# A change to a kernel

A Trainium2 kernel in raw Bass. Each change is traced through the code before it is run; then its result is given, and at the end why.

## The inputs

From the reference program:

~~~python
D_MODEL = 1024
BATCH = 1
SEQ = 128
DEPTH = 2
DEC_BATCH = 1
DEC_SEQ = 256
PAST_LEN = 128
GRID_W = 64
CHUNK = 128
QBLOCK = 128
WINDOW = 128
ROPE_THETA = 10000.0
EPS = 1e-6
NEG_INF = -1e30
A_WIDTH = 512
A_GROUPS = 4
A_GDIM = A_WIDTH // A_GROUPS
B_HEADS = 8
B_KV_HEADS = 2
B_GROUP = B_HEADS // B_KV_HEADS
B_HEAD_DIM = 64
B_WIDTH = B_HEADS * B_HEAD_DIM
B_SCALE = B_HEAD_DIM ** -0.5
EVEN_IN = 2 * A_WIDTH + B_WIDTH + 2 * B_KV_HEADS * B_HEAD_DIM
EVEN_SPLIT = (A_WIDTH, 2 * A_WIDTH, 2 * A_WIDTH + B_WIDTH, 2 * A_WIDTH + B_WIDTH + B_KV_HEADS * B_HEAD_DIM)
C_HEADS = 16
C_Q_LORA = 384
C_KV_LORA = 256
C_NOPE = 64
C_ROPE = 32
C_QK = C_NOPE + C_ROPE
C_V = 64
C_SCALE = C_QK ** -0.5
ODD_IN = C_Q_LORA + C_KV_LORA + C_ROPE
N_GROUPS = 4
EXPERTS_PER_GROUP = 8
N_EXPERTS = N_GROUPS * EXPERTS_PER_GROUP
TOP_K = 2
D_EXPERT = 256
kernel_name = "hybrid_diffusion_prefix_trunk_step"
f32 = jnp.float32
~~~

The reference program's inputs, by name, type and shape:

~~~text
x_prompt: float32 [1, 128, 1024]
x_sample: float32 [1, 256, 1024]
cache_l0_k: float32 [1, 128, 2, 64]
cache_l0_v: float32 [1, 128, 2, 64]
cache_l1_ckv: float32 [1, 128, 256]
cache_l1_kpe: float32 [1, 128, 32]
c: float32 [1, 1024]
c_ctx: float32 [1024]
l0_g_norm1: float32 [1024]
l0_g_norm2: float32 [1024]
l0_w_ada: float32 [1024, 6144]
l0_b_ada: float32 [6144]
l0_w_in: float32 [1024, 1792]
l0_g_vnorm: float32 [512]
l0_w_s: float32 [4, 128, 128]
l0_b_s: float32 [4, 128]
l0_g_q: float32 [64]
l0_g_k: float32 [64]
l0_sink: float32 [8]
l0_w_o: float32 [1024, 1024]
l0_w_rg: float32 [1024, 4]
l0_b_rg: float32 [4]
l0_w_re: float32 [1024, 32]
l0_b_re: float32 [32]
l0_w1: float32 [32, 1024, 256]
l0_w3: float32 [32, 1024, 256]
l0_w2: float32 [32, 256, 1024]
l1_g_norm1: float32 [1024]
l1_g_norm2: float32 [1024]
l1_w_ada: float32 [1024, 6144]
l1_b_ada: float32 [6144]
l1_w_in: float32 [1024, 672]
l1_g_qa: float32 [384]
l1_w_uq: float32 [384, 1536]
l1_g_kva: float32 [256]
l1_w_ukv: float32 [256, 2048]
l1_g_q: float32 [96]
l1_g_k: float32 [96]
l1_w_o: float32 [1024, 1024]
l1_w_rg: float32 [1024, 4]
l1_b_rg: float32 [4]
l1_w_re: float32 [1024, 32]
l1_b_re: float32 [32]
l1_w1: float32 [32, 1024, 256]
l1_w3: float32 [32, 1024, 256]
l1_w2: float32 [32, 256, 1024]
~~~

## The kernel

This version passes the check below. Parts that the changes do not touch are left out, as marked.

~~~python
import math
from contextlib import ExitStack
import numpy as np
import concourse.bass as bass
from concourse import mybir
P = 128
D = 1024
KD = D // P
NT = 3
N_LAYERS = 2
EPS = 1e-6
NEG = -1e30
A_WIDTH = 512
A_GROUPS = 4
# ... lines 15 to 20 left out
QK = 96
# ... lines 22 to 26 left out
NG = 4
EPG = 8
NE = NG * EPG
DE = 256
SLOTS = 64
MAX_BLOCKS = NT * P // SLOTS
OVER = (2 * NT * P) // (SLOTS + 1)
NB = NE + 1 + OVER
RING = 12
SLOT = 2048
U_ADA = ((0, 12, 24), (32, 40))
U_FIRST = ((0, 1, 2, 3), (5, 6, 7, 8))
U_WIN_UV = (4, 9, 10, 11)
U_WIN_QK = (20, 21, 22, 23)
U_WO = (48, 144)
U_MOE = (52, 148)
# ... lines 43 to 60 stand in the diff
    return unit + 1 if unit < U_MOE[0] else unit + 1 - MOE_UNITS
C_ID, C_TRI, C_SEL, C_MASK, C_R0, C_R1, C_IOTA, C_PRI, C_PRI4 = (
    0, 128, 256, 512, 768, 1024, 1152, 1217, 1249)
C_TOK, C_ROW, C_CAND, C_HOME, C_ROWHI, C_PARTS, C_N = 1253, 1256, 1259, 1291, 1323, 1326, 1335
NOWHERE = 2048
RESULT_ROWS = 2 * NT * P
PAIRS = NE // 2
HOME = (HEAD - 1) // 2 + (HEAD - 1) % 2 * PAIRS
# ... lines 69 to 73 left out
PARAM_N = sum(n for _, n in PARAM_COLUMNS)
# ... lines 75 to 109 left out
def shape_constants():
# ... lines 111 to 118 left out
    for col, rot in ((C_R0, HD), (C_R1, ROPE)):
# ... lines 120 to 125 left out
        for t in range(2):
            at = col + t * 2 * rot
# ... lines 128 to 142 left out
SEMS = """cond_in x_in prompt_in con_in late_in rows_in ov_turns_sp ov_turns_pool v_out cache_in ring_full0 ring_full1 ring_full2 ring_full3 ring_full4 ring_full5
 ring_full6 ring_full7 ring_full8 ring_full9 ring_full10 ring_full11 units_used up_done down_done cond_ready
 tiles_cleared rows_cleared ws_in_psum ws_ready m_ready half_ready modT_in_psum mod_ready mod_act mod_dve m_out g1_in ab_in g2_in rms_ready h_ready hT_in_psum hT_act
 hT_dve z_act_done sums_ready gelu_done v_in var_ready var_roots kc_ready roots_ready v_ready qk_ready k_out mixed_in_psum a_ready
 qkT_in_psum qkT_ready kc_in_psum scores_in_psum max_ready probs_ready pT_in_psum pT_act pT_dve
 att_in_psum att_ready catT_in_psum catT_act catT_dve y_in_psum x_updated
 z1_in_psum c_raw_act c_raw_dve c_read c_scales c_roots kv_out l1_out cT_in_psum cT_act cT_dve gains_ready e_in_psum e_squares e_sums e_roots
 q_roots e_act e_dve kqT_in_psum kqT_act kqT_dve exp1_ready probs1_ready prompt_y prompt_x ada_full0 ada_full1 ada_used
 logits_in_psum gexp_in gexp_out eexp_in eexp_out picks_ready rank_in_psum
# ... lines 152 to 158 stand in the diff
    ctx = ExitStack()
    with ctx:
        S = {name: ctx.enter_context(nc.semaphore(name)) for name in SEMS}
        ring_full = [S[f"ring_full{i}"] for i in range(RING)]
        def sb(name, *shape, dt=f32):
            return ctx.enter_context(nc.sbuf_tensor(name, [P, *shape], dt))
        ring = sb("ring", RING, SLOT)
        x = sb("x_tiles", NT, D)
        AB = sb("scale_shift", 4 * D)
# ... lines 168 to 172 left out
        con = sb("constants", C_N)
        ones = sb("ones", P)
        wsT = sb("wsT", A_GROUPS, P)
        par = sb("params", PARAM_N)
# ... lines 177 to 182 left out
        W = sb("scratch", 10 * D)
# ... lines 184 to 195 left out
        ps = ctx.enter_context(nc.psum_tensor("psum", [P, 8, 512], f32))
        ident = con[:, C_ID:C_ID + P]
# ... lines 198 to 200 left out
        def view(tile, at, *shape):
            n = math.prod(shape)
            v = tile[:, at:at + n]
            if len(shape) == 1:
                return v
            names = "abc"[:len(shape)]
            return v.rearrange(f"p ({' '.join(names)}) -> p {' '.join(names)}",
                               **dict(zip(names[1:], shape[1:])))
# ... lines 209 to 213 left out
        def over(ap, axis, shape):
            return ap.unsqueeze(axis).to_broadcast(shape)
# ... lines 216 to 262 left out
        def pair(t, k):
            return view(W, 6144 + (2 * t + k) * D, D) if t < 2 else view(AB, (2 + k) * D, D)
        slotm = view(W, 6400, NT, NB)
        RB = 8704
        picks = view(W, RB, (NT + 1) * NE)
        gexp = view(W, RB + 128, NT, NG)
        ov_numbers = view(W, 10 * D - 6, NT, 2)
        e21 = view(W, RB + 140, NT)
        xT = view(W, 6656, 2, KD, 2 * SLOTS)
        xg = view(AB, 0, 2, D)
        xg_over = W[:, 0:D]
        xT_over = view(AB, 2048, KD, SLOTS)
# ... lines 275 to 286 stand in the diff
        def h_bank(stage, t):
            return H_BANK[stage // 2][t] if stage % 2 else 2 * t
        def cond_of(t):
            return 0 if t == 0 else 1
        MIX0 = [(t, i) for t in range(NT) for i in range(4)]
        def batches(l):
            return [(n, t, i) for n, (t, i) in enumerate(MIX0)]
        MORE_ADA = [range(4 + 2 * n, 6 + 2 * n) if n < 2 else range(6 + n, 7 + n) if n < 10 else () for n in range(len(MIX0))]
# ... lines 295 to 310 left out
        def head_parts(kind, bank):
            width = 2 * NOPE if kind == "kv" else QK
            return ps[:, bank:bank + 2, 0:4 * width].rearrange("p b (h c) -> p b h c", c=width)
        def four(tile):
            return tile.rearrange("p (b h) c -> p b h c", b=2)
        def shift(l, c, k):
            return modT[:, l, (k % 4) * 8 + (k // 4) * 2 + c:(k % 4) * 8 + (k // 4) * 2 + c + 1]
        def scale(l, c, k):
            return modT[:, l, (k % 4) * 8 + (2 + k // 4) * 2 + c:(k % 4) * 8 + (2 + k // 4) * 2 + c + 1]
# ... lines 320 to 335 stand in the diff
                slot = unit % RING
                free(unit)
                dst = ring[:, slot, 0:dst_floats]
                if dims:
                    dst = dst.rearrange("p (k n) -> p k n", k=dims)
                sp.dma_start(dst, src).then_inc(ring_full[slot], 16)
            def load_ada(l, r):
                rows_by_chunk = A[f"l{l}_w_ada"].rearrange("(p k) n -> k p n", k=KD)
                for k in range(KD):
                    load(U_ADA[l][r] + k, SLOT, rows_by_chunk[k, :, r * SLOT:(r + 1) * SLOT])
            def load_wo_unit(l, k):
                load(U_WO[l] + k, 2 * D,
                     A[f"l{l}_w_o"][2 * k * P:(2 * k + 2) * P, :].rearrange("(k p) n -> p k n", p=P), 2)
# ... lines 349 to 354 stand in the diff
                return sp.dma_start(tile, src[:, half * D:(half + 1) * D])
            def load_matrix(l, e, n, tile):
                w = A[f"l{l}_{('w1', 'w3', 'w2')[n]}"]
                if n < 2:
                    src = w[bass.ds(e, 1)].rearrange("e (p k) f -> p (e k f)", k=KD)
                    dst = tile
                else:
# ... lines 362 to 381 stand in the diff
                    if l and (u, n) in ((2, 0), (2, 1)):
                        sp.wait_ge(S["ada_used"], KD)
                    if l and u == 1:
                        sp.wait_ge(S["units_used"], used(U_WO[1] + 3))
                    free(unit)
                    load_expert(l, block_of(u), u, n).then_inc(arrives(u, n), 16)
                sp.wait_ge(S["x_updated"], 6 * l + 3)
                four, five = EARLY
                load_matrix(l, block_of(four), 0, early[four][0][0]).then_inc(S["early_in"], 16)
                sp.wait_ge(S["h_ready"], 3 * (2 * l + 1) + NT)
                load_matrix(l, block_of(four), 1, early[four][1][0]).then_inc(S["early_in"], 16)
# ... lines 393 to 398 stand in the diff
                sp.wait_ge(S["h2_out"], 48 * (l + 1))
                sp.wait_ge(S["gathered"], l * NE + 2)
# ... lines 401 to 409 stand in the diff
                load_matrix(l, mine, 0, early[four][0][0]).then_inc(S["early_in"], 16)
                load_matrix(l, mine, 1, early[four][1][0]).then_inc(S["early_in"], 16)
                sp.wait_ge(S["down_done"], l * NE + four + 1)
                load_matrix(l, mine, 2, early[four][2][0]).then_inc(S["early_in"], 16)
                mine = in_turn(l, block_of(AGAIN[1]))
                sp.wait_ge(S["up_done"], l * NE + five + 1)
                load_matrix(l, mine, 0, early[five][0][0]).then_inc(S["early2_in"], 16)
                load_half(l, mine, 1, 0, early[five][1][0]).then_inc(S["early2_in"], 16)
                load_half(l, mine, 1, 1, early[five][1][1]).then_inc(S["early2_in"], 16)
# ... lines 419 to 430 stand in the diff
                def one(b):
# ... lines 432 to 438 stand in the diff
                        with sp.If(b < count):
                            sp.wait_ge(S[f"ov_free{l}"], b)
                            one(b)
                        sp.end_ifs()
                sp.end_ifs()
            def load_state(l):
                sp.wait_ge(S["up_done"], l * NE + AGAIN[1] + 1)
                for t in range(NT):
                    sp.dma_start(x[:, t, :], X[l][t * P:(t + 1) * P, :]).then_inc(S["x_back"], 16)
            def load_pairs(l):
# ... lines 449 to 451 left out
                for t in range(NT):
                    for k in range(2):
                        sp.dma_start(pair(t, k), Y[(k * NT + t) * P:(k * NT + t + 1) * P, :]).then_inc(S[f"pair_rows{t}"], 16)
            sp.dma_start(cols[:, :], A["conditions"]).then_inc(S["cond_in"], 16)
# ... lines 456 to 468 left out
            for dst, src in late_loads:
                sp.dma_start(dst, src).then_inc(S["late_in"], 16)
            sp.wait_ge(S["rows_cleared"], 1)
            for j in range(4):
                sp.dma_start(m[32 * j:32 * j + 2].rearrange("p l r n -> p (l r n)"), A["rows"][j]).then_inc(S["rows_in"], 16)
# ... lines 474 to 483 left out
            sp.wait_ge(S["up_done"], NE)
            sp.dma_start(ckvw[:, 3, 0:KV_LORA], A["cache_l1_ckv"].rearrange("a s d -> (a s) d")).then_inc(S["cache_in"], 16)
            sp.dma_start(ckvw[:, 3, KV_LORA:], A["cache_l1_kpe"].rearrange("a s d -> (a s) d")).then_inc(S["cache_in"], 16)
# ... lines 487 to 496 left out
            for k in range(KD):
                if k >= 2:
                    sp.wait_ge(S["ada_used"], k - 1)
                sp.dma_start(ring[:, (U_UKV + k % 2) % RING, :], ada[k, :, 2 * SLOT:3 * SLOT]).then_inc(S[f"ada_full{k % 2}"], 16)
# ... lines 501 to 510 left out
        def _(pe):
            def arrived(unit):
                pe.wait_ge(ring_full[unit % RING], 16 * (unit // RING + 1))
            def ada_unit(l, n):
                r, k = divmod(n, KD)
                unit = U_ADA[l][r] + k
# ... lines 517 to 524 left out
            def ada_first(half, u):
                unit = U_FIRST[half][u]
# ... lines 527 to 546 left out
            def transpose_modulation(l, bank):
                pe.wait_ge(S["m_ready"], 3 * l + 1)
                for k in range(4):
                    last = nc.tensor.transpose(ps[:, bank, k * P:(k + 1) * P], m0[:, k * P:(k + 1) * P], ident)
                last.then_inc(S["modT_in_psum"], 1)
            def transpose_h(stage, src, t):
                pe.wait_ge(S["h_ready"], 3 * stage + t + 1)
                for k in range(KD):
                    chunk = src[:, t, k, :] if stage % 2 else src[:, t, k * P:(k + 1) * P]
                    last = nc.tensor.transpose(ps[:, h_bank(stage, t) + k // 4, k % 4 * P:(k % 4 + 1) * P], chunk, ident)
# ... lines 557 to 563 stand in the diff
            def scores(l, b):
                gb, t, i = b
                if gb >= 2:
                    pe.wait_ge(S["probs_ready"], gb - 1)
                par = gb % 2
                nk = P if t == 0 else 384
                for hd in range(2):
                    out = ps[:, 2 * par + hd, 0:nk]
# ... lines 572 to 577 left out
            def transpose_probs(l, b):
                gb, t, i = b
                par = gb % 2
# ... lines 581 to 585 left out
                for kt in range(1 if t == 0 else 3):
                    for hd in range(2):
                        at = hd * 512 if t == 0 else (2 * kt + hd) * P
# ... lines 589 to 591 left out
            def weighted_values(l, b):
                gb, t, i = b
                par = gb % 2
                pe.wait_ge(S["pT_act"], gb + 1)
                pe.wait_ge(S["pT_dve"], gb + 1)
                if gb >= 1:
                    pe.wait_ge(S["att_ready"], gb)
# ... lines 599 to 618 left out
            def transpose_cat(n):
                pe.wait_ge(S["att_ready"], 4 * (n + 1))
# ... lines 621 to 659 left out
            def transpose_rows(buf):
                for half in range(2):
                    for k in range(KD // 2):
                        at = (half * (KD // 2) + k) * P
# ... lines 664 to 674 left out
            def up(par, mine, w1, w3):
                for k in range(KD):
                    for n, w in enumerate((w1, w3)):
                        last = nc.tensor.matmul(ps[64 * n:64 * n + 64, 2 + par, 0:DE], mine[:, k, :],
                                                part(w, k * DE, DE), start=k == 0, stop=k == KD - 1)
                return last
            def transpose_hh():
                for k in range(2):
                    last = nc.tensor.transpose(ps[:, 4, k * P:(k + 1) * P], hh[:, k * P:(k + 1) * P], ident)
                return last
            def down(par, w2):
                for k in range(2):
                    for n in range(2):
                        last = nc.tensor.matmul(ps[64 * n:64 * n + 64, 5 + par, :], hhT[:, par, k, :],
                                                part(w2, k * D + n * 512, 512),
                                                start=k == 0, stop=k == 1)
# ... lines 691 to 715 stand in the diff
                        pe.wait_ge(S["rows_ready"], pair + (l * PAIRS + 3))
                        slot_tokens(u // 2)
                    else:
# ... lines 719 to 760 stand in the diff
                pe.wait_ge(S[f"ov_dve_steps{l}"], 2)
                pe.wait_ge(S["xT_ready"], l * NE + HEAD + 2)
                def one(b):
                    if not isinstance(b, int):
                        pe.wait_ge(S[f"ov_dve_steps{l}"], b * 4 + 1)
                        overflow_tokens().then_inc(S[f"ov_pe_steps{l}"], 1)
                    pe.wait_ge(S[f"ov_x{l}"], b * 16 + 16)
                    transpose_overflow().then_inc(S[f"ov_pe_steps{l}"], 1)
                    pe.wait_ge(S[f"ov_dve_steps{l}"], b * 4 + 3)
                    if not isinstance(b, int):
                        pe.wait_ge(S[f"ov_w{l}"], b * 48)
                    up(0, xT_over, over_matrix(l, 0), over_matrix(l, 1)).then_inc(S[f"ov_pe_steps{l}"], 1)
                    pe.wait_ge(S[f"ov_dve_steps{l}"], b * 4 + 4)
                    transpose_hh().then_inc(S[f"ov_pe_steps{l}"], 1)
                    pe.wait_ge(S[f"ov_act_steps{l}"], b * 3 + 2)
                    down(0, over_matrix(l, 2)).then_inc(S[f"ov_pe_steps{l}"], 1)
                one(0)
                with pe.If(count > 1):
                    with pe.Fori(1, OVER + 1) as b:
                        with pe.If(b < count):
                            one(b)
                        pe.end_ifs()
                pe.end_ifs()
            def router(l):
                def logits(t):
# ... lines 786 to 789 left out
                    last.then_inc(S["logits_in_psum"], 1)
# ... lines 791 to 825 left out
            def project0(units, width, columns, signal):
                for k in range(KD):
# ... lines 828 to 834 left out
                    unit = units[k // 2]
# ... lines 836 to 838 left out
                    for t in range(NT):
                        for n, (c0, c1) in enumerate(columns):
                            at = k % 2 * width
# ... lines 842 to 855 left out
            nc.tensor.transpose(ps[:, 6, 0:P], kc[:, :], ident).then_inc(S["kc_in_psum"], 1)
# ... lines 857 to 923 left out
            def expand(n):
                kind, t, hb = UNITS[n]
                bank = unit_bank(n)
# ... lines 927 to 935 left out
                if kind == "kv":
                    for k in range(2):
                        arrived(U_UKV + k)
                        for q in range(2):
                            at = hb * 1024 + q * 512
# ... lines 941 to 943 left out
                else:
                    pe.wait_ge(S["cT_act"], c_count(t, (3,)))
                    for k in range(3):
                        arrived(U_UQ + k)
                        for q in range(2):
                            at = hb * 768 + q * 384
# ... lines 950 to 982 left out
            def transpose_probs1(n):
                kind, i, t = ATT1[n]
                pe.wait_ge(S["probs1_ready"], n + 1)
                pe.wait_ge(S["pT_act"], len(MIX0) + n)
                pe.wait_ge(S["pT_dve"], len(MIX0) + n)
                for c in range(4 if kind == "prompt" else 6):
                    src = c if kind == "prompt" else c % 2 * 3 + c // 2
# ... lines 990 to 992 left out
            def weighted_values1(n):
                kind, i, t = ATT1[n]
                pe.wait_ge(S["pT_act"], len(MIX0) + n + 1)
                pe.wait_ge(S["pT_dve"], len(MIX0) + n + 1)
                pe.wait_ge(S["att_ready"], len(MIX0) + n)
# ... lines 998 to 1015 left out
            def project_prompt(hf, ks):
                if ks[0] == 0:
                    if hf:
                        pe.wait_ge(S["prompt_x"], 1)
                    else:
                        pe.wait_ge(S["m_ready"], 6)
                        pe.wait_ge(S["att_ready"], len(MIX0) + 4)
# ... lines 1023 to 1035 left out
            def project_sample(t):
                pe.wait_ge(S["att_ready"], len(MIX0) + len(ATT1) - 2 + t)
# ... lines 1038 to 1087 left out
        def _(act):
# ... lines 1089 to 1093 left out
            act.dma_start(x[:, 0, :], A["x_prompt"].rearrange("a s d -> (a s) d")).then_inc(S["prompt_in"], 16)
            act.dma_start(x[:, 1:3, :], A["x_sample"].rearrange("a (t s) d -> s (a t) d", t=2)).then_inc(S["x_in"], 16)
            act.dma_start(con[:, :], A["shape_constants"]).then_inc(S["con_in"], 16)
# ... lines 1097 to 1100 left out
            def rms(stage, tiles=range(NT)):
                if stage % 2:
                    nc.scalar.activation(warm[:, :], eps[:, :], ACT.Sqrt)
                for t in tiles:
# ... lines 1105 to 1108 left out
                    nc.scalar.activation(ss[:, 4 + t:5 + t], ss[:, t:t + 1], ACT.Sqrt, bias=eps[:, :],
                                         scale=1.0 / D).then_inc(S["rms_ready"], 1)
            def put_state(l, t):
                act.dma_start(X[l][t * P:(t + 1) * P, :], x[:, t, :]).then_inc(S["x_out"], 16)
            def evac_h(stage, dst, t):
                act.wait_ge(S["hT_in_psum"], 3 * stage + t + 1)
                if stage % 2 and t == 2:
                    act.wait_ge(S["logits_in_psum"], 3 * (stage // 2) + 1)
# ... lines 1117 to 1128 left out
            def exps(l, b):
                gb, t, i = b
                par = gb % 2
# ... lines 1132 to 1143 left out
            def evac_pT(l, b):
                gb, t, i = b
                par = gb % 2
# ... lines 1147 to 1150 left out
                if t == 0:
                    nc.scalar.copy(pT[:, par, 0, 0:P], ps[:, 4, 0:P]).then_inc(S["pT_act"], 1)
# ... lines 1153 to 1167 left out
            def experts(l):
                base = l * NE
                def gate(e, u):
                    act.wait_ge(S["up_done"], e + (base + 1))
                    nc.scalar.activation(silu, ps[0:64, 2 + u % 2, 0:DE], ACT.Silu).then_inc(S["silu_ready"], 1)
# ... lines 1173 to 1177 left out
                def take_out(e, u, i):
                    par = u % 2
                    act.wait_ge(S["down_done"], e + (base + 1))
                    if u >= 2 or not isinstance(i, int) or i > 0:
                        act.wait_ge(S[f"y_out{par}"], i * 32 + 16 * (base // 2 + u // 2))
                    nc.scalar.copy(ysb[:, par, :], ps[:, 5 + par, :]).then_inc(S["y_evac"], 1)
# ... lines 1184 to 1204 left out
            def overflow(l):
                act.wait_ge(S["route_ready"], l + 1)
                count = act.value_load(ovi[0:1, l, 15:16], min_val=1, max_val=OVER + 1)
                def one(b):
                    act.wait_ge(S[f"ov_pe_steps{l}"], b * 5 + 3)
                    nc.scalar.activation(silu, ps[0:64, 2, 0:DE], ACT.Silu).then_inc(S[f"ov_act_steps{l}"], 1)
                    act.wait_ge(S[f"ov_pe_steps{l}"], b * 5 + 4)
                    nc.scalar.copy(hhT[:, 0, :, :], ps[:, 4, 0:2 * P].rearrange("p (k s) -> p k s", k=2)[:, :, SLOTS:])\
                        .then_inc(S[f"ov_act_steps{l}"], 1)
                    act.wait_ge(S[f"ov_pe_steps{l}"], b * 5 + 5)
                    nc.scalar.copy(y_over, ps[:, 5, :]).then_inc(S[f"ov_act_steps{l}"], 1)
                one(0)
                with act.If(count > 1):
                    with act.Fori(1, OVER + 1) as b:
                        with act.If(b < count):
                            act.wait_ge(S[f"ov_out{l}"], b * 16)
                            one(b)
                        act.end_ifs()
                act.end_ifs()
            def scale_pair(l, t):
                act.wait_ge(S[f"pair_rows{t}"], 32 * (l + 1))
                nc.scalar.activation(pair(t, 0), pair(t, 0), ACT.Identity, scale=gates[:, t, 0:1]).then_inc(S["pair_scaled"], 1)
# ... lines 1227 to 1305 left out
            def evac_c(t):
                act.wait_ge(S["cT_in_psum"], C_ORDER.index(t) + 1)
                bank = 4 if t == 2 else 6
# ... lines 1309 to 1312 left out
            def unit(n):
# ... lines 1314 to 1318 left out
                if kind == "kv":
# ... lines 1320 to 1324 left out
                    at = 24 + n % 2 * 8
# ... lines 1326 to 1336 left out
            def evac_heads(n):
                kind, t, hb = UNITS[n]
                act.wait_ge(S["kqT_in_psum"], n + 1)
                src = ps[0:QK, 6, :].rearrange("p (h q) -> p h q", h=4)
# ... lines 1341 to 1343 left out
                else:
                    nc.scalar.copy(qT1[0:QK, t, hb * HALF:hb * HALF + 4, :], src).then_inc(S["kqT_act"], 1)
            def exps1(n):
                kind, i, t = ATT1[n]
                act.wait_ge(S["max_ready"], len(MIX0) + n + 1)
                if n >= 2:
                    act.wait_ge(S["pT_in_psum"], len(MIX0) + n - 1)
                heads, width, bank = (4, P, P) if kind == "prompt" else (2, 384, 512)
                for h in range(heads):
                    fq = 136 + 16 * t + heads * i + h
                    bk = score_bank(n) + h * bank // 512
                    src = ps[:, bk, h * bank % 512:h * bank % 512 + width]
# ... lines 1356 to 1359 left out
            def evac_pT1(n):
                act.wait_ge(S["pT_in_psum"], len(MIX0) + n + 1)
                if n >= 2:
                    act.wait_ge(S["att_in_psum"], len(MIX0) + n - 1)
# ... lines 1364 to 1386 left out
            act.sem_inc(S["c_roots"], 1)
# ... lines 1388 to 1423 left out
        def _(dve):
# ... lines 1425 to 1466 left out
            def modulation_columns(l, bank):
                dve.wait_ge(S["modT_in_psum"], l + 2)
                at = 2 * KD + 48 * l
# ... lines 1470 to 1492 left out
            def evac_h(stage, dst, t):
                dve.wait_ge(S["hT_in_psum"], 3 * stage + t + 1)
                if stage % 2 and t == 2:
                    dve.wait_ge(S["logits_in_psum"], 3 * (stage // 2) + 1)
# ... lines 1497 to 1512 left out
            def maxima(l, b):
                gb, t, i = b
                par = gb % 2
# ... lines 1516 to 1518 left out
                if t:
                    at = 2 * P if t == 1 else P
# ... lines 1521 to 1530 left out
            def evac_pT(l, b):
                gb, t, i = b
                par = gb % 2
# ... lines 1534 to 1537 left out
                if t == 0:
                    V.tensor_copy(pT[:, par, 0, P:2 * P], ps[:, 5, 0:P]).then_inc(S["pT_dve"], 1)
                else:
                    V.tensor_copy(pT[:, par, 2, :], ps[:, 5, 0:2 * P]).then_inc(S["pT_dve"], 1)
            def normalize(l, b):
                gb, t, i = b
                par = gb % 2
# ... lines 1545 to 1550 left out
                V.tensor_tensor(dst, ps[:, 6, 0:P].rearrange("p (v d) -> p v d", v=2), r, ALU.mult)\
                    .then_inc(S["att_ready"], 1)
# ... lines 1553 to 1585 left out
            def one_hot(j, buf, first=None):
                both = row_numbers.rearrange("p t (h j) -> p t h j", h=2)
                mine = slice(j, j + 1) if isinstance(j, int) else bass.ds(j, 1)
                V.tensor_copy(numbers[:, buf, :, 0:2].unsqueeze(3), both[:, :, :, mine])
                for h in range(2):
# ... lines 1591 to 1593 left out
                    last = V.tensor_tensor(dst[:, :, h * SLOTS:(h + 1) * SLOTS], over(slot_number, 1, [P, NT, SLOTS]),
                                           slotm[:, :, column].to_broadcast([P, NT, SLOTS]), ALU.is_equal)
                last.then_inc(S["rows_ready"], 1)
            at = [RB + 143]
            def new(*shape):
                at[0] += math.prod(shape)
                return view(W, at[0] - math.prod(shape), *shape)
            picks_by_tile = picks[:, 0:NT * NE].rearrange("p (t n) -> p t n", t=NT)
            lgg, key4, gmask = new(NT, NG), new(NT, NG), new(NT, NG)
            le, key = new(NT, NE), new(NT, NE)
# ... lines 1604 to 1609 stand in the diff
            scan = [new(16 + NE), new(16 + NE)]
            blks, mods = new(2, NT), new(2, NT)
# ... lines 1612 to 1619 stand in the diff
                V.memset(picks[:, NT * NE:], 0.0)
                for b in range(2):
                    V.tensor_copy(numbers[:, b, :, 2], con[:, C_TOK:C_TOK + NT])
                V.tensor_copy(low_numbers[:, :, :], con[:, C_PARTS:C_PARTS + 3 * NT].rearrange("p (t n) -> p t n", t=NT))
                V.tensor_tensor(ov_numbers[:, :, 0], con[:, C_TOK:C_TOK + NT],
                                con[:, C_PARTS + 2:C_PARTS + 3].to_broadcast([P, NT]), ALU.add)
                dve.wait_ge(S["logits_in_psum"], 3 * (l + 1))
# ... lines 1627 to 1630 left out
                V.tensor_tensor(gexp, lgg, over(top[0], 2, [P, NT, NG]), ALU.subtract).then_inc(S["gexp_in"], 1)
# ... lines 1632 to 1651 left out
            def route_blocks(l):
# ... lines 1653 to 1671 left out
                for n in range(5):
                    src = scan[n % 2]
# ... lines 1674 to 1735 left out
            def experts(l):
# ... lines 1737 to 1742 left out
                def take_tokens(j, buf):
                    dve.wait_ge(S["idx_in_psum"], l * PAIRS + 2 if isinstance(j, int) and j < 2 else j + (l * PAIRS + 1))
# ... lines 1745 to 1757 left out
                def ahead(e, j, u):
# ... lines 1759 to 1814 left out
            def overflow(l):
                dve.wait_ge(S["route_ready"], l + 1)
                count = dve.value_load(ovi[0:1, l, 15:16], min_val=1, max_val=OVER + 1)
                dve.wait_ge(S["xT_ready"], l * NE + HEAD + 2)
                def one(b):
                    if not isinstance(b, int):
                        one_hot_block(b, S[f"ov_dve_steps{l}"])
                        overflow_rows(l, b)
                    dve.wait_ge(S[f"ov_pe_steps{l}"], b * 5 + 2)
                    for half in range(2):
                        last = V.tensor_copy(xT_over[:, half * 4:half * 4 + 4, :],
                                             ps[:, half, :].rearrange("p (k s) -> p k s", s=P)[:, :, 0:SLOTS])
                    last.then_inc(S[f"ov_dve_steps{l}"], 1)
                    dve.wait_ge(S[f"ov_act_steps{l}"], b * 3 + 1)
                    V.tensor_tensor(hh[64:128, :], silu, ps[64:128, 2, 0:DE], ALU.mult).then_inc(S[f"ov_dve_steps{l}"], 1)
                    dve.wait_ge(S[f"ov_pe_steps{l}"], b * 5 + 5)
                    dve.sem_inc(S[f"ov_free{l}"], 1)
                one(0)
                with dve.If(count > 1):
                    with dve.Fori(1, OVER + 1) as b:
                        with dve.If(b < count):
                            dve.wait_ge(S[f"ov_out{l}"], b * 16)
                            one(b)
                        dve.end_ifs()
                dve.end_ifs()
                dve.sem_inc(S["ov_passed"], 1)
            def combine(l, t):
# ... lines 1842 to 1848 left out
                dve.wait_ge(S["x_back"], 48 * (l + 1))
# ... lines 1850 to 1872 left out
            dve.sem_inc(S["m_ready"], 1)
# ... lines 1874 to 1893 left out
            for t in range(NT):
                mine = qk(t)
# ... lines 1896 to 1910 left out
                if t == 0:
                    V.tensor_tensor(mine, mine, gqk[:, :], ALU.mult).then_inc(S["qk_ready"], 1)
# ... lines 1913 to 1960 left out
            def evac_c(t):
                dve.wait_ge(S["cT_in_psum"], C_ORDER.index(t) + 1)
# ... lines 1963 to 1965 left out
                bank = 5 if t == 2 else 7
# ... lines 1967 to 1979 left out
            def unit(n):
                kind, t, hb = UNITS[n]
                parts = head_parts(kind, unit_bank(n))
                mine = kw[:, n % 3, :, :]
                sums = squares_of(n)[:, 0:HALF * (NOPE if kind == "kv" else QK)].rearrange("p (h c) -> p h c", h=HALF)
                if kind == "kv":
                    at = 24 + n % 2 * 8
# ... lines 1987 to 2000 left out
                    V.tensor_tensor(mine[:, :, NOPE:], over(kr[:, t, :], 1, [P, HALF, ROPE]),
                                    over(rn, 2, [P, HALF, ROPE]), ALU.mult).then_inc(S["e_dve"], 1)
# ... lines 2003 to 2006 left out
                if t == 0:
                    V.tensor_tensor(rot, rot, over(gqr, 1, [P, HALF, ROPE]), ALU.mult).then_inc(S["e_dve"], 1)
# ... lines 2009 to 2019 left out
            def evac_heads(n):
                kind, t, hb = UNITS[n]
                dve.wait_ge(S["kqT_in_psum"], n + 1)
                src = ps[0:QK, 7, :].rearrange("p (h q) -> p h q", h=4)
                heads = slice(hb * HALF + 4, hb * HALF + 8)
                if kind == "kv":
                    V.tensor_scalar(kT1[0:QK, heads, KEY_AT[t], :], src, gcol[0:QK, :], None, ALU.mult).then_inc(S["kqT_dve"], 1)
                else:
                    V.tensor_copy(qT1[0:QK, t, heads, :], src).then_inc(S["kqT_dve"], 1)
            def maxima1(n):
# ... lines 2030 to 2033 left out
                dve.wait_ge(S["scores_in_psum"], len(MIX0) + n + 1)
# ... lines 2035 to 2047 left out
            def evac_pT1(n):
                dve.wait_ge(S["pT_in_psum"], len(MIX0) + n + 1)
                if n >= 2:
                    dve.wait_ge(S["att_in_psum"], len(MIX0) + n - 1)
                if ATT1[n][0] == "prompt":
                    dve.sem_inc(S["pT_dve"], 1)
                else:
                    V.tensor_copy(pT1[:, n % 2, 512:768], ps[:, 5, 0:2 * P]).then_inc(S["pT_dve"], 1)
            def evac_out1(n):
                kind, i, t = ATT1[n]
                dve.wait_ge(S["att_in_psum"], len(MIX0) + n + 1)
                if kind == "prompt":
                    V.tensor_copy(catT1[:, 2 * i:2 * i + 2, 0, :], ps[:, 6, 0:2 * P].rearrange("p (k q) -> p k q", k=2))\
                        .then_inc(S["att_ready"], 1)
                else:
                    V.tensor_copy(catT1[:, i, t, :], ps[:, 6, 0:P]).then_inc(S["att_ready"], 1)
# ... lines 2064 to 2145 left out
        def _(pool):
# ... lines 2147 to 2173 left out
            def overflow(l):
                pool.wait_ge(S["route_ready"], l + 1)
                count = pool.value_load(ovi[0:1, l, 15:16], min_val=1, max_val=OVER + 1)
                def one(b):
                    if not isinstance(b, int):
                        fetch_overflow(l, b)
                    pool.wait_ge(S[f"ov_act_steps{l}"], b * 3 + 3)
                    pool.sem_inc(S["ov_turns_pool"], 1)
                    pool.indirect_dma_start(Y.rearrange("r (n d) -> (r n) d", n=2), bass.IndirectOffsetOnAxis(ov_rows[:, 1:2], 0),
                                            y_over, None, bounds_check=2 * RESULT_ROWS - 1, oob_is_err=False)\
                        .then_inc(S[f"ov_out{l}"], 16)
                    if not isinstance(b, int):
                        pool.wait_ge(S[f"ov_out{l}"], b * 16 + 16)
                        pool.sem_inc(S["ov_turns_pool"], 1)
                one(0)
                with pool.If(count > 1):
                    with pool.Fori(1, OVER + 1) as b:
                        with pool.If(b < count):
                            one(b)
                        pool.end_ifs()
                pool.end_ifs()
# ... lines 2195 to 2236 left out
def kernel(**inputs):
# ... lines 2238 to 2247 left out
    A = {k[3:]: nc.dram_tensor(k, v.shape, mybir.dt.from_np(v.dtype), kind="ExternalInput").ap()
# ... lines 2249 to 2257 left out
~~~

## The check

Each version is built for the chip and then run in the instruction-level simulator with its race detector on. The run must end, and the outputs must be finite and agree with the reference within bounds. A version can fail by a data race, a semaphore race, a deadlock, NaN or inf, wrong values, a read of memory that it has not written, or a refusal by the build. The simulator fills memory that was never written with NaN and refuses most reads of bytes that still belong to an earlier tile.

## Change 1, to the kernel above

~~~diff
--- before.py
+++ after.py
@@ -43,18 +43,17 @@
 U_WIN1 = 136
 U_UQ = 139
 U_UKV = 142
-S_MOE = (U_MOE[0] % RING, U_MOE[1] % RING)
 HEAD = 20
 EARLY = (4, 5)
 AGAIN = (10, 11)
-MOE_UNITS = 3 * (NE - len(EARLY) - len(AGAIN))
+AHEAD = 6
+MOE = [(e, n) for e in range(NE) if e not in EARLY + AGAIN for n in range(3) if (e, n) != (AHEAD, 0)] + [None]
+MOE_UNITS = len(MOE)
 UV = 2 * A_WIDTH
 QKV = EVEN_IN - UV
 LOOPED = HEAD // 4 - 1
-def group(e):
-    return e if e < EARLY[0] else e - 2 if e < AGAIN[0] else e - 4
-def held(g):
-    return g if g < EARLY[0] else g + 2 if g < AGAIN[0] - 2 else g + 4
+def moe_unit(l, e, n):
+    return U_MOE[l] + MOE.index((e, n))
 def early_tile(e):
     return EARLY[AGAIN.index(e)] if e in AGAIN else e
 def used(unit):
@@ -152,7 +151,7 @@
  route_ready order_ready rows_ready h2_out idx_in_psum idx_ready xg_in0 xg_in1 gathered xT_ready silu_ready hh_ready hhT_in_psum
  hhT_ready y_evac y_out0 y_out1 pair_scaled pair_rows0 pair_rows1 pair_rows2
  out_done act_chain dve_chain
- early_in early2_in x_out x_back ov_passed ov_free0 ov_free1 ov_w0 ov_w1 ov_pe_steps0 ov_pe_steps1 ov_act_steps0 ov_act_steps1 ov_dve_steps0 ov_dve_steps1 ov_out0 ov_out1 ov_x0 ov_x1""".split()
+ early_in early2_in early3_in x_out x_back ov_passed ov_free0 ov_free1 ov_w0 ov_w1 ov_pe_steps0 ov_pe_steps1 ov_act_steps0 ov_act_steps1 ov_dve_steps0 ov_dve_steps1 ov_out0 ov_out1 ov_x0 ov_x1""".split()
 def trunk(nc, A, O, Y, M, H, X):
     f32, i32, bf16 = mybir.dt.float32, mybir.dt.int32, mybir.dt.bfloat16
     ALU, ACT, AX = mybir.AluOpType, mybir.ActivationFunctionType, mybir.AxisListType.X
@@ -275,12 +274,17 @@
         rows_over = view(AB, 2560, NT, SLOTS)
         early = {EARLY[0]: ((G[:, :, :].rearrange("p c n -> p (c n)"),), (AB[:, 2 * D:4 * D],), (mods_all[:, 0:SLOT],)),
                  EARLY[1]: ((x[:, 0:2, :].rearrange("p t n -> p (t n)"),), (x[:, 2, :], W[:, 0:D]), (W[:, D:3 * D],))}
+        masks_gone = con[:, C_SEL:C_R1]
+        gains_gone = par[:, 0:4 * DE]
+        spatial_gone = wsT[:, :, :].rearrange("p g t -> p (g t)")[:, 0:DE]
+        tokens_gone = W[:, 3456:3456 + D]
+        w1_ahead = tuple(masks_gone[:, k * DE:(k + 1) * DE] for k in range(3)) + \
+            tuple(gains_gone[:, k * DE:(k + 1) * DE] for k in range(4)) + (spatial_gone,)
         def part(w, at, n):
             if not isinstance(w, tuple):
                 return w[:, at:at + n]
-            if len(w) == 1:
-                return w[0][:, at:at + n]
-            return w[at // D][:, at % D:at % D + n]
+            size = SLOT // len(w)
+            return w[at // size][:, at % size:at % size + n]
         y_over = view(AB, 2752, 512)
         H_BANK = ((2, 0, 4), (2, 6, 4))
         LOGITS_BANK = (6, 0)
@@ -320,16 +324,16 @@
         block = ctx.enter_context(nc.Block())
         @block.sync
         def _(sp):
-            def taken(l, q, n):
-                if q == group(HEAD - 1):
+            def taken(l, i):
+                e, n = MOE[i] or MOE[i - RING]
+                if e == HEAD - 1:
                     sp.wait_ge(S["ov_passed"], l + 1)
                 else:
-                    sp.wait_ge(S["up_done" if n < 2 else "down_done"], l * NE + held(q) + 1)
+                    sp.wait_ge(S["up_done" if n < 2 else "down_done"], l * NE + e + 1)
             def free(unit):
                 last = unit - RING
                 if last >= U_MOE[0] and last < U_WIN1:
-                    q, n = divmod(last - U_MOE[0], 3)
-                    taken(0, q, n)
+                    taken(0, last - U_MOE[0])
                 elif last >= 0:
                     sp.wait_ge(S["units_used"], used(last))
             def load(unit, dst_floats, src, dims=None):
@@ -349,6 +353,10 @@
             def load_wo(l):
                 for k in range(4):
                     load_wo_unit(l, k)
+            def load_chunks(l, e, k, tile):
+                w = A[f"l{l}_w1"]
+                src = w[bass.ds(e, 1)].rearrange("e (p k) f -> p (e k f)", k=KD)
+                return sp.dma_start(tile, src[:, k * DE:k * DE + tile.shape[1]])
             def load_half(l, e, n, half, tile):
                 w = A[f"l{l}_{('w1', 'w3')[n]}"]
                 src = w[bass.ds(e, 1)].rearrange("e (p k) f -> p (e k f)", k=KD)
@@ -362,20 +370,30 @@
                     src = w[bass.ds(e, 1)].rearrange("e (k p) d -> p (e k) d", p=P)
                     dst = tile.rearrange("p (k d) -> p k d", k=2)
                 return sp.dma_start(dst, src)
-            def load_expert(l, e, g, n):
-                return load_matrix(l, e, n, ring[:, (S_MOE[l] + 3 * g + n) % RING, :])
+            def load_expert(l, mine, e, n):
+                tile = ring[:, moe_unit(l, e, n) % RING, :]
+                if (e, n) == (AHEAD, 1):
+                    return load_half(l, mine, 1, 1, tile[:, 0:D])
+                return load_matrix(l, mine, n, tile)
             def block_of(e):
                 return e // 2 + e % 2 * PAIRS
             def in_turn(l, column):
                 at = slice(column, column + 1) if isinstance(column, int) else bass.ds(column, 1)
                 return sp.value_load(order[0:1, l, at], min_val=0, max_val=NE - 1)
             def load_experts(l):
-                def arrives(g, n):
-                    return ring_full[(S_MOE[l] + 3 * g + n) % RING]
+                def arrives(e, n):
+                    return ring_full[moe_unit(l, e, n) % RING]
                 first = [(u, n) for u in range(4) for n in range(3)]
                 if l:
                     first = first[0:3] + first[6:8] + first[3:6] + first[8:]
                 for u, n in first:
+                    if (u, n) == ((0, 0) if l else (2, 2)):
+                        sp.wait_ge(S["att_ready"], len(MIX0))
+                        if l:
+                            sp.wait_ge(S["up_done"], AHEAD + 1)
+                        load_chunks(l, block_of(AHEAD), 0, masks_gone).then_inc(S["early3_in"], 16)
+                        load_chunks(l, block_of(AHEAD), 3, gains_gone).then_inc(S["early3_in"], 16)
+                        load_chunks(l, block_of(AHEAD), 7, spatial_gone).then_inc(S["early3_in"], 16)
                     unit = U_MOE[l] + 3 * u + n
                     if l and u == 0 and n == 0:
                         sp.wait_ge(S["scores_in_psum"], len(MIX0) + len(ATT1))
@@ -393,6 +411,8 @@
                 sp.wait_ge(S["modT_in_psum"], 3)
                 sp.wait_ge(S["m_out"], 32 * (l + 1))
                 load_matrix(l, block_of(four), 2, early[four][2][0]).then_inc(S["early_in"], 16)
+                sp.wait_ge(S["logits_in_psum"], 3 * (l + 1))
+                load_half(l, block_of(AHEAD), 1, 0, tokens_gone).then_inc(S["early3_in"], 16)
                 sp.wait_ge(S["x_out"], 48 * (l + 1))
                 load_matrix(l, block_of(five), 0, early[five][0][0]).then_inc(S["early2_in"], 16)
                 load_half(l, block_of(five), 1, 0, early[five][1][0]).then_inc(S["early2_in"], 16)
@@ -401,9 +421,9 @@
                 load_half(l, block_of(five), 1, 1, early[five][1][1]).then_inc(S["early2_in"], 16)
                 load_matrix(l, block_of(five), 2, early[five][2][0]).then_inc(S["early2_in"], 16)
                 for e in range(five + 1, five + 5):
-                    for n in range(3):
-                        taken(l, group(e) - 4, n)
-                        load_expert(l, block_of(e), group(e) % 4, n).then_inc(arrives(group(e) % 4, n), 16)
+                    for n in range(1 if e == AHEAD else 0, 3):
+                        taken(l, MOE.index((e, n)) - RING)
+                        load_expert(l, block_of(e), e, n).then_inc(arrives(e, n), 16)
                 sp.wait_ge(S["order_ready"], l + 1)
                 mine = in_turn(l, block_of(AGAIN[0]))
                 sp.wait_ge(S["up_done"], l * NE + four + 1)
@@ -419,12 +439,17 @@
                 sp.wait_ge(S["down_done"], l * NE + five + 1)
                 load_matrix(l, mine, 2, early[five][2][0]).then_inc(S["early2_in"], 16)
                 for e in range(AGAIN[1] + 1, NE):
-                    if group(e) == group(HEAD - 1) + 4:
-                        overflow(l)
                     mine = in_turn(l, block_of(e))
                     for n in range(3):
-                        taken(l, group(e) - 4, n)
-                        load_expert(l, mine, group(e) % 4, n).then_inc(arrives(group(e) % 4, n), 16)
+                        if MOE.index((e, n)) == MOE.index((HEAD - 1, 0)) + RING:
+                            overflow(l)
+                            mine = in_turn(l, block_of(e))
+                        taken(l, MOE.index((e, n)) - RING)
+                        load_expert(l, mine, e, n).then_inc(arrives(e, n), 16)
+                if l == 0:
+                    skipped = len(MOE) - 1
+                    taken(l, skipped - RING)
+                    sp.sem_inc(ring_full[(U_MOE[l] + skipped) % RING], 16)
             def overflow(l):
                 sp.wait_ge(S["route_ready"], l + 1)
                 count = sp.value_load(ovi[0:1, l, 15:16], min_val=1, max_val=OVER + 1)
@@ -432,7 +457,7 @@
                     column = bass.ds(b, 1) if not isinstance(b, int) else slice(b, b + 1)
                     e = sp.value_load(ovi[0:1, l, column], min_val=0, max_val=NE - 1)
                     for n in range(3):
-                        load_expert(l, e, group(HEAD - 1) % 4, n).then_inc(S[f"ov_w{l}"], 16)
+                        load_expert(l, e, HEAD - 1, n).then_inc(S[f"ov_w{l}"], 16)
                     sp.sem_inc(S["ov_turns_sp"], 1)
                 with sp.If(count > 1):
                     with sp.Fori(1, OVER + 1) as b:
@@ -557,7 +582,7 @@
                 last.then_inc(S["hT_in_psum"], 1)
             def keep_running(products, bank):
                 for _ in range(products):
-                    nc.tensor.matmul(ps[:, bank, :], ident, con[:, 0:512], start=True, stop=True)
+                    nc.tensor.matmul(ps[:, bank, :], ident, over(ident, 1, [P, 4, P]), start=True, stop=True)
             def wait_hT(stage, tiles=NT):
                 pe.wait_ge(S["hT_act"], 3 * stage + tiles)
                 pe.wait_ge(S["hT_dve"], 3 * stage + tiles)
@@ -691,25 +716,35 @@
                 return last
             def experts(l):
                 base = l * NE
-                def slot(g, n):
-                    return (S_MOE[l] + 3 * g + n) % RING
-                def matrix(g, n):
-                    return early[early_tile(g[0])][n] if isinstance(g, tuple) else ring[:, slot(g, n), :]
-                def filled(g, n, i):
-                    if isinstance(g, tuple):
-                        turns = 2 * l + (2 if g[0] in AGAIN else 1)
-                        if early_tile(g[0]) == EARLY[0]:
+                def matrix(e, n):
+                    if e in EARLY + AGAIN:
+                        return early[early_tile(e)][n]
+                    if (e, n) == (AHEAD, 0):
+                        return w1_ahead
+                    tile = ring[:, moe_unit(l, e, n) % RING, :]
+                    if (e, n) == (AHEAD, 1):
+                        return tokens_gone, tile[:, 0:D]
+                    return tile
+                def filled(e, n):
+                    if e in EARLY + AGAIN:
+                        turns = 2 * l + (2 if e in AGAIN else 1)
+                        if early_tile(e) == EARLY[0]:
                             pe.wait_ge(S["early_in"], 48 * turns)
                         else:
                             pe.wait_ge(S["early2_in"], 64 * turns)
-                    else:
-                        pe.wait_ge(ring_full[slot(g, n)], i * 16 + 16 * ((U_MOE[l] + 3 * g + n) // RING + 1))
-                def step(e, u, g, i, pair=None, ahead=True):
+                        return
+                    if e == AHEAD and n < 2:
+                        pe.wait_ge(S["early3_in"], 64 * (l + 1))
+                    if (e, n) != (AHEAD, 0):
+                        unit = moe_unit(l, e, n)
+                        pe.wait_ge(ring_full[unit % RING], 16 * (unit // RING + 1))
+                def step(e, pair=None, ahead=True):
+                    u = e % 4
                     par = u % 2
                     pe.wait_ge(S["xT_ready"], e + (base + 2 - par))
                     for n in range(2):
-                        filled(g, n, i)
-                    up(par, xT[:, u // 2, :, par * SLOTS:(par + 1) * SLOTS], matrix(g, 0), matrix(g, 1)).then_inc(S["up_done"], 1)
+                        filled(e, n)
+                    up(par, xT[:, u // 2, :, par * SLOTS:(par + 1) * SLOTS], matrix(e, 0), matrix(e, 1)).then_inc(S["up_done"], 1)
                     if not ahead:
                         return
                     if par == 0:
@@ -719,42 +754,40 @@
                         buf = (u + 1) // 2 % 2
                         pe.wait_ge(S[f"xg_in{buf}"], pair * 8 + 16 * l * (7 + buf) + (16 if u == 1 else 8))
                         transpose_rows(buf)
-                def down_step(e, u, g, i):
+                def down_step(e):
                     pe.wait_ge(S["hhT_ready"], e + (base + 1))
-                    filled(g, 2, i)
+                    filled(e, 2)
                     pe.wait_ge(S["y_evac"], e + (base + 1))
-                    down(u % 2, matrix(g, 2)).then_inc(S["down_done"], 1)
+                    down(e % 2, matrix(e, 2)).then_inc(S["down_done"], 1)
                 def rest(e):
                     pe.wait_ge(S["hh_ready"], e + (base + 1))
                     transpose_hh().then_inc(S["hhT_in_psum"], 1)
-                def place(e):
-                    return e % 4, (e,) if e in EARLY + AGAIN else group(e) % 4, group(e) // 4
                 pe.wait_ge(S["rows_ready"], l * PAIRS + 1)
                 gather(0)
                 pe.wait_ge(S["rows_ready"], l * PAIRS + 2)
                 slot_tokens(0)
                 slot_tokens(1)
                 gather(1)
-                step(0, *place(0), pair=0)
+                step(0, pair=0)
                 rest(0)
                 for e in range(1, HEAD):
                     if e == HEAD - 1:
                         pe.wait_ge(S["idx_ready"], l * PAIRS + HEAD // 2 + 2)
                         pe.wait_ge(S[f"ov_dve_steps{l}"], 1)
                         overflow_tokens().then_inc(S[f"ov_pe_steps{l}"], 1)
-                    step(e, *place(e), pair=e // 2)
-                    down_step(e - 1, *place(e - 1))
+                    step(e, pair=e // 2)
+                    down_step(e - 1)
                     rest(e)
-                down_step(HEAD - 1, *place(HEAD - 1))
+                down_step(HEAD - 1)
                 overflow(l)
                 for e in range(HEAD, NE):
-                    step(e, *place(e), pair=e // 2, ahead=e + (4 if e % 2 == 0 else 1) < NE)
+                    step(e, pair=e // 2, ahead=e + (4 if e % 2 == 0 else 1) < NE)
                     if e > HEAD:
-                        down_step(e - 1, *place(e - 1))
+                        down_step(e - 1)
                     rest(e)
-                down_step(NE - 1, *place(NE - 1))
+                down_step(NE - 1)
             def over_matrix(l, n):
-                return ring[:, (S_MOE[l] + 3 * (group(HEAD - 1) % 4) + n) % RING, :]
+                return ring[:, moe_unit(l, HEAD - 1, n) % RING, :]
             def overflow(l):
                 pe.wait_ge(S["route_ready"], l + 1)
                 count = pe.value_load(ovi[0:1, l, 15:16], min_val=1, max_val=OVER + 1)
@@ -1604,6 +1637,7 @@
             top = [new(NT), new(NT), new(NT)]
             pg, wk = new(NT), new(NT, 2)
             pick2 = [new(NT, NE), new(NT, NE)]
+            LE_AT = RB + 143 + 3 * NT * NG
             RANK_AT = at[0]
             rank, jumps, blk, mod = new(NT, NE), new(NT, NE), new(NT, NE), new(NT, NE)
             cnt, nover, ofs, first_row = new(NE), new(NE), new(NE), new(NE)
@@ -1612,8 +1646,8 @@
             hit = new(NT, OVER + 1)
             row_numbers, ov_row_numbers = new(NT, NE), new(NT, OVER + 1)
             twice, taken_from = new(NE), new(1)
-            assert at[0] <= 10 * D - 24
-            obs, obs2, obe = view(W, 3840, OVER, NE), view(W, RANK_AT, OVER, NE), view(W, 4192, OVER)
+            assert at[0] <= 10 * D - 24 and LE_AT + OVER * NE + OVER <= RANK_AT
+            obs, obs2, obe = view(W, LE_AT, OVER, NE), view(W, RANK_AT, OVER, NE), view(W, LE_AT + OVER * NE, OVER)
             def router(l):
                 for b in range(2):
                     V.memset(scan[b][:, 0:16], 0.0)
~~~

### Trace

1. The diff in order.
- Constants: `S_MOE`, `group` and `held` go. `MOE` lists ring loads without experts 4, 5, 10, 11 and without (6, 0), plus one `None`.
- `SEMS` gains `early3_in`.
- Views `masks_gone`, `gains_gone`, `spatial_gone`, `tokens_gone` and `w1_ahead` are added; `part` divides by tuple length.
- SP: `taken`, `free`, `load_chunks`, `load_expert` and the load loops change, overflow moves, and a `sem_inc` stands in for the skipped unit.
- `keep_running` reads a broadcast identity.
- PE: `matrix`, `filled`, `step`, `down_step` and `over_matrix` are keyed by expert.
- DVE: `obs` and `obe` move from W 3840/4192 to `LE_AT`.

2. Unit numbers. Experts 0..3 give indices 0..11; (6,1) and (6,2) are 12 and 13; experts 7, 8, 9 start at 14, 17, 20; expert 12 starts at 23; expert 31 ends at 23+59 = 82; `None` is 83. The length is 84, equal to the old 3*28. So 52+84 = 136 = `U_WIN1`, and `used` keeps its arithmetic.

3. Ring reuse. The slot of (6,1), unit 64, is 4, last held by (0,0). `taken(l, 0)` waits `up_done` for e=0. (6,2) takes (0,1)'s slot; (7,0) takes (0,2)'s and waits `down_done` 1; (9,2), index 22, takes index 10 = (3,1). Then (12,0) takes 11 = (3,2) with a `down_done` wait, and (12,1) takes (6,1) with `up_done` 7. Last, (31,2), 82, takes 70 = (27,2), `down_done` 28. Each wait names the reader of the matrix that leaves.

4. Can these waits form a cycle? Loads for experts 6..9 need at most `up_done` 4 and `down_done` 3, and experts 0..3 are already loaded. The AGAIN loads wait for experts 4 and 5, whose tiles are filled earlier. Loading 12 waits at most for `up_done` 7 and `down_done` 7, and expert 7 is loaded, so PE reaches them. No cycle arises.

5. Overflow. (19,0) is 23+21 = 44; plus 12 is 56, and (23,0) is 23+33 = 56. The call thus falls before expert 23 with n=0, as before, and `mine` is read again afterwards. Overflow weights go to the slots of 44..46, which `over_matrix` also computes. Their next users are 56..58, where `MOE[44]` has e = 19, so `taken` waits `ov_passed`. Experts 20..22 occupy 47..55 and are disjoint. This closes.

6. The skipped unit. Unit 52+83 = 135 has slot 3. Its predecessor is unit 123, index 71 = (28,0). SP waits `up_done` 29, so PE has already passed its wait for 16*(123//12+1) = 176; `sem_inc` then brings the semaphore to 192. Unit 147 is next on slot 3; `free(147)` reaches `taken(0, 83)`, where `MOE[83] or MOE[71]` again yields expert 28. PE wants 16*13 = 208, and the units 3, 15, ..., 147 number 13 with the skipped one. Without the increment this would hang; with it the count is exact. Layer 1 has no later ring unit, so omitting it there is harmless.

7. Does layer 1 agree? `U_MOE[1]` = 148, slot 4. `free` of 148..159 has last 136..147, which goes to `units_used`. The PE threshold is 16*(unit//12+1) by absolute unit, equal to the old `i*16` form with i = index//12. For (6,1) of layer 1, 160//12+1 = 14, after units 4..148 on slot 4 gave 13 increments. Correct.

8. Expert 6's w1. `load_chunks` writes chunks 0..2 to 768 columns (con 256..1023), 3..6 to 1024 columns of `par`, and 7 to 256 columns of `wsT`. `part` uses size 2048//8 = 256, so chunk k is `w[k]` whole. Pairs give 1024 and single tuples 2048, matching the earlier halves and `w2` offsets up to 1536. The w3 first half is in `tokens_gone`, and `load_half(l, mine, 1, 1, tile[:, 0:D])` puts the second half at ring columns 0..1023, as `matrix` returns.

9. `early3_in`: three chunk DMAs and one half give 64 per layer. `filled` waits 64*(l+1), the full sum of everything issued by then. Can layer 1 increments satisfy or confuse layer 0's wait? Layer 1 first waits `up_done` 7, which follows PE's wait and its reads. The full-sum wait also meets the DMA rule of the Trainium skill's DMA page that only the full count means landed.

10. First overwrite of con, par and wsT. In layer 0 the loads precede (2,2), after `att_ready` 12. Is that late enough? The twelve first-layer attention batches are over, so masks and R0 rotations used before scores are finished. R1 starts at 1024 and ident/TRI end at 256, outside the range. `keep_running`, which read con 0:512, now reads only `ident`. Reads of `C_MASK`, of the spatial mixing and some of the first 1024 parameters are in left-out lines; nothing printed reads them later. Could this wait hang? `load_experts(0)` reaches it at unit 60, whose own `free` needs `used(48)`, a w_o unit used after attention. It asks for nothing later.

11. `keep_running` operand: ident unsqueezed to [P,4,P] with step 0 gives 512 moving columns, into one bank of 512 fp32. Columns count 4*128 = 512, within one bank; a source may repeat. The Trainium skill's TensorE page allows 128×512 moving. The result is scratch, so its value does not matter.

12. `tokens_gone` is W 3456..4479. It meets neither `early` W 1024..3071, nor `xg_over` 0..1023, nor `slotm` at 6400. Old `obs` at 3840 did meet it, which is why it moves. The load waits `logits_in_psum` 3*(l+1), after the router's last logits matmul. The former tenant is defined in left-out lines. SP waiting here does not block logits, as all later SP loads are expert weights.

13. `obs` at 8704+143+36 = 8883. OVER = 768//65 = 11, so 352+11 = 363 columns. Between `LE_AT` and `RANK_AT`: le and key 192, top 9, pg 3, wk 6, pick2 192, total 402. The assert holds: 8883+363 ≤ 9285. Do live picks get overwritten? `obs2` already covers rank, jumps, blk and most of mod, so the overflow step is done after ranks are dead; `picks` and `gexp` sit below 8847. The uses of pick2 and wk after that point are in left-out lines.

14. PE rewrite. `u = e % 4` equals the old `place`, `down(e % 2)` equals `u % 2`, and thresholds on `xT_ready`, `hhT_ready` and `y_evac` are unchanged. `filled(6, 0)` skips the ring and `filled(6, 2)` waits only for its ring unit. In printed lines no user of `group`, `held` or `S_MOE` is left.

15. Weighing. No printed line yields a fault: ring counts, overflow placement, tuple slicing and semaphore totals all close. The riskiest new access is the early overwrite of con, par and wsT, ordered by `sp.wait_ge(S["att_ready"], len(MIX0))`; next is the reuse of le/pick2 by `obs`. The forecast is a pass, with remaining doubt over a late reader of those bytes.

Verdict before the run: it passes the check (chance of passing: 71 in 100).

### Result

The version passed the check. It also gave the right result on a Trainium2 chip.

## Why change 1 passed

A near version failed with a data race:

~~~text
RaceCondition: Single-core race (core 0)
READ(constants) without proper synchronization with prior op WRITE(constants) that updates early3_in to 16, but this READ only waited on early3_in >= 0. The prior op is SDMA packets on HWDGE queue of SP (qSPDynamicHW) engines 0,1,2,3,4,5,6,7,8,9,10,11,12,13,14,15 (#69 on engine 0).
Prior Instruction I-171 :  SP DMACopy wait:S[att_ready]>=12 out=[dt.float32@constants_set+256:[[1335, 128], [1, 768]]] in=[dt.float32@in_l0_w1_set+786432:[[2048, 128], [1, 768]]] queue=qSPDynamicHW mode=Copy oob_is_err=True cce_op=AluOpType.bypass single_packet=False ant_dge_precooked=True  update:S[early3_in]+=16
[cut]
~~~

From that version to this one:

~~~diff
--- before.py
+++ after.py
@@ -583,5 +583,5 @@
             def keep_running(products, bank):
                 for _ in range(products):
-                    nc.tensor.matmul(ps[:, bank, :], ident, con[:, 0:512], start=True, stop=True)
+                    nc.tensor.matmul(ps[:, bank, :], ident, over(ident, 1, [P, 4, P]), start=True, stop=True)
             def wait_hT(stage, tiles=NT):
                 pe.wait_ge(S["hT_act"], 3 * stage + tiles)
~~~

The easiest break is the early write of expert 6's w1. `load_chunks(l, block_of(AHEAD), 0, masks_gone)` fills constants columns 256 to 1023 while PE may still be issuing filler products. The old `keep_running` streamed `con[:, 0:512]`, so 256 of its columns (256 to 511) lay in that target. `sp.wait_ge(S["att_ready"], len(MIX0))` orders the load after the twelve attention batches, not after later filler matmuls. The filler result is not the point, because the read itself conflicts.

The line that holds is `over(ident, 1, [P, 4, P])`. It still streams 4*128 = 512 columns, but reads only constants 0 to 127. The near version differs in that line alone. Its message names I-171, waiting `att_ready>=12`, writing `constants_set+256` for 768 columns and raising `early3_in` to 16, against a READ that waited on `early3_in` >= 0. The reader is cut from the message; since only this line differs and the version with the new operand passes, it is the `keep_running` matmul. The source offset 786432 = 3*128*2048 fits `block_of(6)` = 3.

The rule is the checker's, given by the message: an overlapping PE read and SP DMA write need a wait that orders them. The new operand removes the overlap, so no wait is needed.

The trace in hindsight. The forecast was right. Step 10 decided it, noting that `keep_running` "now reads only `ident`", but did not work out the 256-column overlap.

Step 15 is incomplete, not false: it names only `sp.wait_ge(S["att_ready"], len(MIX0))` as what orders the overwrite. The near version has that same wait and races, so the wait alone is not enough; the changed `keep_running` operand closes the gap.

Step 12 is false: "all later SP loads are expert weights". `load_state`, `load_pairs` and the `cache_l1_ckv` load come later too; the `load_state` and cache loads wait on `up_done`, so its conclusion stands.

Steps 10, 12 and 13 rested on left-out readers of `par`, `wsT`, old W data and `pick2`. The pass settles those doubts for the simulator, and the chip result was right.

To carry over. When a load is moved earlier into a buffer thought dead, list every later reader of those columns, including filler matmuls whose results are discarded. Check that the wait on the load covers them or that their operands miss the range.
